# A change to a kernel

A Trainium2 kernel in raw Bass. Each change is traced through the code before it is run; then its result is given, and at the end why.

## The inputs

From the reference program:

~~~python
D_MODEL = 1024
BATCH = 1
SEQ = 256
DEPTH = 1
HEAD_DIM = 64
SCALE = HEAD_DIM ** -0.5
NSA_HEADS = 8
NSA_GROUPS = 2
NSA_HPG = NSA_HEADS // NSA_GROUPS
CMP_LEN = 32
CMP_STRIDE = 16
CMP_HIDDEN = 128
SEL_BLOCK = 64
SEL_TOPN = 8
WINDOW = 256
WIN_QBLOCK = 128
MOBA_HEADS = 4
MOBA_BLOCK = 256
MOBA_TOPK = 3
MEM_LEN = 256
MEM_HEADS = 4
GATHER_QCHUNK = 32
N_BRANCHES = 3
D_FF = -(-8 * D_MODEL // (3 * 256)) * 256
REL_BUCKETS = 32
REL_MAX_DIST = 128
N_BIAS_HEADS = NSA_HEADS + MOBA_HEADS
RMS_EPS = 1e-6
NEG_INF = -1e30
FORCE_SCORE = 1e4
NSA_Q_W = NSA_HEADS * HEAD_DIM
NSA_KV_W = NSA_GROUPS * HEAD_DIM
NSA_GATE_W = NSA_HEADS * 3
MOBA_W = MOBA_HEADS * HEAD_DIM
MEM_W = MEM_HEADS * HEAD_DIM
SPLIT_SIZES = (NSA_Q_W,) + (NSA_KV_W,) * 6 + (NSA_GATE_W,) + (MOBA_W,) * 3 + (MEM_W,) + (D_MODEL,) * N_BRANCHES
IN_WIDTH = sum(SPLIT_SIZES)
kernel_name = 'hybrid_nsa_moba_memory_block'
_drawn_inputs = setup_inputs
def setup_inputs(seed: int = 0) -> dict:
    key = jax.random.key(seed)
    ks = jax.random.split(key, 24)
    def nrm(k, shape, scale):
        return jax.random.normal(k, shape, jnp.float32) * scale
    def gain(k):
        return 1.0 + 0.05 * jax.random.normal(k, (DEPTH, D_MODEL), jnp.float32)
    return {
        'x': nrm(ks[0], (BATCH, SEQ, D_MODEL), 1.0),
        'mem': nrm(ks[1], (BATCH, MEM_LEN, D_MODEL), 1.0),
        'rel_bias': nrm(ks[2], (REL_BUCKETS, N_BIAS_HEADS), 0.1),
        'pre_mix_g': gain(ks[3]),
        'mem_norm_g': gain(ks[4]),
        'post_mix_g': gain(ks[5]),
        'w_in': nrm(ks[6], (DEPTH, D_MODEL, IN_WIDTH), D_MODEL ** -0.5),
        'cmp_pos_k': nrm(ks[7], (DEPTH, CMP_LEN, HEAD_DIM), 0.02),
        'cmp_w1_k': nrm(ks[8], (DEPTH, CMP_LEN * HEAD_DIM, CMP_HIDDEN), (CMP_LEN * HEAD_DIM) ** -0.5),
        'cmp_w2_k': nrm(ks[9], (DEPTH, CMP_HIDDEN, HEAD_DIM), CMP_HIDDEN ** -0.5),
        'cmp_pos_v': nrm(ks[10], (DEPTH, CMP_LEN, HEAD_DIM), 0.02),
        'cmp_w1_v': nrm(ks[11], (DEPTH, CMP_LEN * HEAD_DIM, CMP_HIDDEN), (CMP_LEN * HEAD_DIM) ** -0.5),
        'cmp_w2_v': nrm(ks[12], (DEPTH, CMP_HIDDEN, HEAD_DIM), CMP_HIDDEN ** -0.5),
        'w_mem_kv': nrm(ks[13], (DEPTH, D_MODEL, 2 * MEM_W), D_MODEL ** -0.5),
        'w_nsa_o': nrm(ks[14], (DEPTH, NSA_Q_W, D_MODEL), NSA_Q_W ** -0.5),
        'w_moba_o': nrm(ks[15], (DEPTH, MOBA_W, D_MODEL), MOBA_W ** -0.5),
        'w_mem_o': nrm(ks[16], (DEPTH, MEM_W, D_MODEL), MEM_W ** -0.5),
        'w_mix_out': nrm(ks[17], (DEPTH, D_MODEL, D_MODEL), D_MODEL ** -0.5),
        'pre_ffn_g': gain(ks[18]),
        'post_ffn_g': gain(ks[19]),
        'w_ffn_gate': nrm(ks[20], (DEPTH, D_MODEL, D_FF), D_MODEL ** -0.5),
        'w_ffn_up': nrm(ks[21], (DEPTH, D_MODEL, D_FF), D_MODEL ** -0.5),
        'w_ffn_down': nrm(ks[22], (DEPTH, D_FF, D_MODEL), D_FF ** -0.5),
    }
def setup_inputs(seed=0):
    import zlib
    import numpy as np
    out = dict(_drawn_inputs(seed))
    spreads = {}
    factors = {'mem_norm_g': 2.885, 'cmp_pos_k': 64.0, 'cmp_pos_v': 14.984, 'rel_bias': 3.505}
    for name, (base, spread) in spreads.items():
        noise = np.random.default_rng([zlib.crc32(name.encode()), seed]).standard_normal(out[name].shape)
        drawn = base * np.exp(spread * noise) if base else spread * noise
        out[name] = __import__('jax').numpy.asarray(drawn.astype(out[name].dtype))
    for name, factor in factors.items():
        out[name] = (out[name] * factor).astype(out[name].dtype)
    return out
~~~

## The kernel

This version passes the check below. Parts that the changes do not touch are left out, as marked.

~~~python
from contextlib import ExitStack
import concourse.bass as bass
from concourse import mybir
F32 = mybir.dt.float32
F32R = mybir.dt.float32r
ALU = mybir.AluOpType
ACT = mybir.ActivationFunctionType
AX = mybir.AxisListType.X
P = 128
SEQ = 256
TILES = SEQ // P
D = 1024
KD = D // P
HD = 64
SCALE = HD ** -0.5
NSA_H, GROUPS, HPG = 8, 2, 4
MOBA_H, MEM_H = 4, 4
BIAS_H = NSA_H + MOBA_H
CMP_LEN, CMP_STRIDE, CMP_HID = 32, 16, 128
NCMP = (SEQ - CMP_LEN) // CMP_STRIDE + 1
PAIRS = CMP_LEN // 2
BUCKETS, MAX_DIST = 32, 128
D_FF = 2816
KF = D_FF // P
EPS = 1e-6
MASKED = -1e30
C_Q, C_KC, C_VC, C_KS, C_VS, C_KW, C_VW, C_GN = 0, 512, 640, 768, 896, 1024, 1152, 1280
C_QM, C_KM, C_VM, C_QX, C_GATES = 1304, 1560, 1816, 2072, 2328
ATT_W = C_GATES
SLICE = 512
ATT_TAIL = ATT_W - 4 * SLICE
RAW, SUBS = 4, 4
AHEAD = SUBS - 1
B_ATT, B_MEMKV, B_TAIL, B_GATE, B_MOBA, B_GATE_MEM, B_MEM, B_NSA, B_MIX, B_GU, B_DOWN = 0, 4, 5, 6, 10, 12, 14, 16, 18, 20, 31
GU_BLOCKS, GU_W = 11, 256
U_GU, U_DOWN = 32, 54
UNITS = U_DOWN + 2 * KF // 4
V_GATE, V_MOBA, V_GATE_MEM, V_MEM, V_NSA, V_MIX, V_GU, V_DOWN = 24, 40, 42, 50, 52, 56, 2 * U_GU, 2 * U_DOWN
JOBS = 24
Q_NSA, Q_MOBA, Q_MEM, Q_HEADS = 0, 8, 12, 16
K_MEM, K_SEL, K_WIN, K_MOBA, K_HEADS = 0, 4, 6, 8, 12
QK_BATCHES = [("q", Q_NSA, 1, 4), ("q", Q_NSA + 2, 1, 4), ("compress", 0, 0, 0), ("k", K_SEL, 2, 1),
              ("q", Q_MOBA, 2, 1), ("k", K_MOBA, 2, 1), ("k", K_MEM, 2, 1), ("q", Q_MEM, 2, 1)]
QK_COMPRESS, QK_LAST = 2, 7
G_W, MASK_W = 384, 127
G_ROOM = 32
def job_plan():
    jobs = []
    for m in range(MOBA_H):
        jobs.append(("moba", m, Q_MOBA + m, K_MOBA + m, NSA_H + m))
    for m in range(MEM_H):
        jobs.append(("mem", m, Q_MEM + m, K_MEM + m, None))
    for h in range(NSA_H):
        for kind, first in (("sel", K_SEL), ("win", K_WIN)):
            jobs.append((kind, h, Q_NSA + h, first + h // HPG, h))
    return jobs
def pair_of(job):
    return job // 2 if job < 8 else 4 + (job - 8) // 4
def ends_pair(job):
    return job % 2 == 1 if job < 8 else (job - 8) % 4 == 3
CMP_SLOT = 4
def t_count(job):
    return job + 1 if job < CMP_SLOT - 1 else job + 2
def look_ahead(n):
    return AHEAD - 1 if n < 6 else AHEAD
def build_layer(nc, a, out, g_scratch):
    jobs = job_plan()
    xf = a["x"][0].rearrange("(t p) d -> p t d", p=P)
    memf = a["mem"][0].rearrange("(t p) d -> p t d", p=P)
    gxt, memt = a["gx"], a["memt"].rearrange("(k p) n -> p k n", p=P)
    outf = out[0].rearrange("(t p) d -> p t d", p=P)
    def rows(name):
        return a[name][0].rearrange("(k p) n -> p k n", p=P)
    w_in, w_memkv = rows("w_in"), rows("w_mem_kv")
    w_nsa, w_moba, w_mem, w_mix = rows("w_nsa_o"), rows("w_moba_o"), rows("w_mem_o"), rows("w_mix_out")
    w_gate, w_up, w_down = rows("w_ffn_gate"), rows("w_ffn_up"), rows("w_ffn_down")
    with ExitStack() as ctx:
        def sb(name, shape, dt=F32, stack=ctx):
            return stack.enter_context(nc.sbuf_tensor(name, shape, dt))
        def psum(name, shape):
            return ctx.enter_context(nc.psum_tensor(name, shape, F32))
        def sem(name):
            return ctx.enter_context(nc.semaphore(name))
# ... lines 84 to 111 left out
        with ExitStack() as s:
            pat = sb("pat", [P, TILES, 4 * SLICE], F32, s)
            pct = sb("pct", [P, GROUPS, SEQ], F32, s)
            kvm = sb("kvm", [P, TILES, 2 * 256], F32, s)
            with ExitStack() as early:
                x0 = sb("x0", [P, TILES, D], F32, early)
            qst = sb("qst", [P, Q_HEADS, SEQ], F32R, s)
            khh = sb("khh", [P, K_HEADS, SEQ], F32R, s)
            klo = sb("klo", [P, K_HEADS, SEQ], F32R, s)
            tb = sb("tb", [P, BIAS_H, 256], F32, s)
            tbc = sb("tbc", [P, TILES, NSA_H, 16], F32, s)
            with ExitStack() as early:
                rel = sb("rel", [BUCKETS, BIAS_H], F32, early)
                onehot = sb("onehot", [BUCKETS, SEQ], F32, early)
                grow = sb("grow", [BIAS_H, G_W], F32, early)
            with ExitStack() as early:
                kvc = sb("kvc", [P, 2, SEQ], F32, early)
                hx = sb("hx", [P, 3, 4 * NCMP], F32, early)
                hidk = sb("hidk", [P, GROUPS * NCMP], F32, early)
                hidv = sb("hidv", [P, GROUPS, HPG, 32], F32, early)
                gcmp = sb("gcmp", [P, 2, PAIRS, GROUPS * NCMP], F32, early)
            sx = sb("sx", [P, 2, 512], F32, s)
            pts = sb("pts", [P, 2, 512], F32, s)
            post = sb("post", [P, 2, CMP_LEN], F32, s)
            c_km = C_KM - SLICE
            pcz = pat[:, :, c_km:c_km + GROUPS * HPG * 32].rearrange("p t (g i c) -> p t g i c", g=GROUPS, i=HPG)
            w2k = sb("w2k", [CMP_HID, 2, HD], F32, s)
            w2v = sb("w2v", [CMP_HID, HD], F32, s)
            ckeys = sb("ckeys", [P, GROUPS, 2, 16], F32R, s)
            vcz = pat[:, :, 0:HPG * HD].rearrange("p g (i d) -> p g i d", i=HPG)
            xc = sb("xc", [P, TILES, NSA_H, 16], F32, s)
            cst = sb("cst", [P, 4, TILES * NSA_H], F32, s)
            gsig = sb("gsig", [P, TILES, 3 * NSA_H], F32, s)
            jst = sb("jst", [P, 5, JOBS, TILES], F32, s)
        with late:
            ah = sb("ah", [P, KF, SEQ], F32R, late)
            al = sb("al", [P, KF, SEQ], F32R, late)
            yb = sb("yb", [P, TILES, D], F32, late)
            tmp = sb("tmp", [P, TILES, SLICE], F32, late)
            silu = sb("silu", [P, TILES, GU_W], F32, late)
            act_tok = sb("act_tok", [P, TILES, GU_W], F32, late)
            xs = sb("xs", [P, TILES, D], F32, late)
            gpost = sb("gpost", [P, D], F32, late)
        acc = psum("acc", [P, 2, TILES, 512])
        sbank = psum("sbank", [P, 2, 512])
        ptb = psum("ptb", [P, 512])
        ob = psum("ob", [P, 512])
        quad = [sbank[:, 0], sbank[:, 1], ptb[:], ob[:]]
        loaded = [sem(f"loaded{i}") for i in range(RAW)]
        hi_done = sem("hi_done")
# ... lines 162 to 178 left out
        tbc_done = sem("tbc_done")
        qk_pe, qk_hi, qk_ev = sem("qk_pe"), sem("qk_hi"), [sem("qk_ev0"), sem("qk_ev1")]
        cmp_g, cmp_pe, cmp_dve, cmp_act = sem("cmp_g"), sem("cmp_pe"), sem("cmp_dve"), sem("cmp_act")
        s_done, x_done, e_done, r_done, p_done = (sem("s_done"), sem("x_done"), sem("e_done"), sem("r_done"),
                                                  sem("p_done"))
        t_done, te_done, pv_done = sem("t_done"), sem("te_done"), sem("pv_done")
        oh_done, ol_done = sem("oh_done"), sem("ol_done")
        silu_done, prod_done, at_done, ah_done, al_done = (sem("silu_done"), sem("prod_done"), sem("at_done"),
                                                           sem("ah_done"), sem("al_done"))
# ... lines 188 to 191 left out
        def width(v):
            return ATT_TAIL if v // 4 == B_TAIL else SLICE
        def pat_col(c):
            return c - SLICE if c >= SLICE else 3 * SLICE + c
        def prob_cols(kind, t):
            if kind == "mem":
                return 256 * t, 256 * t + 256
            return (0, 128) if t == 0 else (128, 384)
        def stacked(beta, side):
            kind, first, step, second = QK_BATCHES[beta]
            h0 = first + second * side
            return slice(h0, h0 + step + 1, step)
        def qk_bank(beta):
            bank = ob[:] if beta == QK_LAST else sbank[:, beta % 2]
            return bank.rearrange("p (a n) -> p a n", a=2)
        def half_rows(side):
            return slice(HD * side, HD * side + HD)
        def pair_queries(dst, src):
            return (dst.rearrange("p (i g d) -> p g i d", g=GROUPS, i=HPG),
                    src.rearrange("p (g i d) -> p g i d", g=GROUPS, i=HPG))
        @block.sync
        def _(sp):
            def free_slot(u):
                if isinstance(u, int) and u < RAW:
                    return
                sp.wait_ge(lo_done, 2 * (u - RAW) + 3)
            def unit(u, slot, parts):
                free_slot(u)
                for dst, src in parts:
                    sp.dma_start(dst, src).then_inc(loaded[slot], 32 // len(parts))
            def plain(u, src, k0, c0, w=SLICE):
                unit(u, u % RAW, [(raw[:, u % RAW, :, 0:w], src[:, k0:k0 + 4, c0:c0 + w])])
            def x_columns(k0, k1):
                return slice(G_ROOM + SEQ * k0, G_ROOM + SEQ * k1)
# ... lines 226 to 234 left out
            def projection(b):
                w, c, width = (w_memkv, 0, SLICE) if b == B_MEMKV else \
                    (w_in, SLICE * min(b, B_MEMKV), ATT_TAIL if b == B_TAIL else SLICE)
                for half in range(2):
                    plain(2 * b + half, w, 4 * half, c, width)
# ... lines 240 to 265 left out
            def gate_up(i, j):
                for half in range(2):
                    u, slot = U_GU + 2 * i + half, (2 * j + half) % RAW
                    unit(u, slot, [(raw[:, slot, :, GU_W * c:GU_W * c + GU_W],
                                    w[:, 4 * half:4 * half + 4, bass.ds(i * GU_W, GU_W)])
                                   for c, w in enumerate((w_gate, w_up))])
# ... lines 272 to 289 left out
        def _(pool):
# ... lines 291 to 297 left out
            nc.gpsimd.memset(hidv[:], 0.0).then_inc(zeroed, 1)
            pool.wait_ge(mm_done, 4)
            for kv, name in enumerate(("cmp_w1_k", "cmp_w1_v")):
                nc.gpsimd.dma_start(w1[:, kv], a[name][0].rearrange("(j p) n -> p j n", p=P)).then_inc(cmpd, 16)
            for rep in range(2):
                nc.gpsimd.dma_start(w2k[:, rep, :], a["cmp_w2_k"][0]).then_inc(cmpd, 16)
            nc.gpsimd.dma_start(w2v[:], a["cmp_w2_v"][0]).then_inc(cmpd, 16)
            pool.wait_ge(posd, 16)
            pool.wait_ge(qk_ev[0], 2)
            pool.wait_ge(zeroed, 4)
            pieces = 0
            for kv in range(2):
                for g in range(GROUPS):
                    for jj in range(2):
                        src = kvc[HD * g:HD * g + HD, kv, jj:jj + 1]
                        pos = post[HD * g:HD * g + HD, kv, jj:jj + 1]
                        nc.gpsimd.tensor_tensor(
                            gcmp[HD * jj:HD * jj + HD, kv, :, NCMP * g:NCMP * g + NCMP],
                            bass.AP(src.tensor, src.offset, [src.ap[0], [2, PAIRS], [CMP_STRIDE, NCMP]]),
                            bass.AP(pos.tensor, pos.offset, [pos.ap[0], [2, PAIRS], [0, NCMP]]), ALU.add).then_inc(cmp_g, 1)
                        pieces += 1
                        pool.wait_ge(cmp_g, pieces)
            nc.gpsimd.memset(vcz, 0.0).then_inc(zeroed, 1)
            pool.wait_ge(tb_d, 16)
            pool.wait_ge(zeroed, 3)
            for t, seen in ((0, 7), (1, NCMP)):
                src = tb[:, 0:NSA_H, 96 + P * t:97 + P * t]
                nc.gpsimd.tensor_copy(tbc[:, t, :, 0:seen],
                                      bass.AP(src.tensor, src.offset, [src.ap[0], [SEQ, NSA_H], [-CMP_STRIDE, seen]])
                                      ).then_inc(tbc_done, 1)
            pool.wait_ge(qk_pe, QK_LAST - 1)
            nc.gpsimd.memset(pcz, 0.0).then_inc(zeroed, 1)
            for n, (kind, *_r) in enumerate(jobs):
                pool.wait_ge(r_done, n + 1)
                for t in range(TILES):
                    lo, hi = prob_cols(kind, t)
                    ins = nc.gpsimd.tensor_scalar(sx[:, n % 2, lo:hi], sx[:, n % 2, lo:hi], jst[:, 4, n, t:t + 1], 1.0,
                                                  ALU.mult, ALU.mult)
                ins.then_inc(p_done, 1)
            pool.wait_ge(pv_done, JOBS)
            nc.gpsimd.dma_start(xs[:], xf).then_inc(xsd, 16)
            nc.gpsimd.dma_start(gpost[:], bass.AP(a["post_mix_g"].tensor, 0, [[0, P], [1, D]])).then_inc(gpostd, 16)
            for n in range(2):
                for t in range(TILES):
                    pool.wait_ge(ev[t], B_MEM + n + 1)
                    c = slice(SLICE * n, SLICE * n + SLICE)
                    moba, mem = gates[:, t, D:2 * D], gates[:, t, 2 * D:3 * D]
                    nc.gpsimd.tensor_tensor(moba[:, c], moba[:, c], mem[:, c], ALU.add).then_inc(m_done, 1)
            def residual(t):
                y = yb[:, t, SLICE:D]
                pool.wait_ge(ev[t], B_MIX + 2)
                pool.wait_ge(rstd_done, 3 + t)
                nc.gpsimd.tensor_scalar(y, y, rstd[:, 2, t:t + 1], 1.0, ALU.mult, ALU.mult).then_inc(scaled, 1)
                pool.wait_ge(scaled, t + 1)
                nc.gpsimd.tensor_tensor(xs[:, t, SLICE:D], xs[:, t, SLICE:D], y, ALU.add).then_inc(x1_done[1], 1)
            pool.wait_ge(xsd, 16)
            for t in range(TILES):
                residual(t)
            nc.gpsimd.dma_start(gpost[:], bass.AP(a["post_ffn_g"].tensor, 0, [[0, P], [1, D]])).then_inc(gpostd, 16)
        @block.scalar
        def _(act):
# ... lines 359 to 363 left out
            def hi(v, slot, half, w, first_load):
                act.wait_ge(loaded[slot], first_load)
                if not (isinstance(v, int) and v < SUBS):
                    act.wait_ge(mm_done, v - SUBS + 1)
                k = (2 * slot + half) % SUBS
                nc.scalar.activation(wh[:, k, :, 0:w], raw[:, slot, 2 * half:2 * half + 2, 0:w], ACT.Copy).then_inc(hi_done, 1)
            def first_hi(s):
                act.wait_ge(sub0d[s], 16)
                nc.scalar.activation(wh[:, 0, s], raw[:, 0, s], ACT.Copy).then_inc(hi_done, 1)
            def hi_to(v_end):
                while split[0] <= min(v_end, 2 * UNITS - 1):
                    v = split[0]
                    u = v // 2
                    hi(v, u % RAW, v % 2, width(v), 32 * (u // RAW + 1))
                    split[0] += 1
            def wait_block(b, t, v_last):
                if t == 0:
                    act.wait_ge(acc0_done, b + 1)
                else:
                    act.wait_ge(mm_done, v_last + 1)
            def round_hi(r, j):
                act.wait_ge(tp_done, 4 * (r - 2) + j + 1)
                bank = quad[j]
                if r == 3:
                    t, k0 = j // 2, 4 * (j % 2)
                    for kk in range(4):
                        g = 2 * KD + k0 + kk
                        ins = nc.scalar.activation(xh[:, k0 + kk, P * t:P * t + P], bank[:, P * kk:P * kk + P], ACT.Copy,
                                                   scale=gcol[:, g:g + 1])
                    ins.then_inc(th_done, 1)
# ... lines 394 to 398 left out
            def x_hi(k):
                if k in (0, 1, 2, 4):
                    act.wait_ge(xtd[min(k, 3)], 16)
                nc.scalar.activation(xh[:, k], xt0[:, k], ACT.Copy, scale=gcol[:, KD + k:KD + k + 1]).then_inc(xh_done, 1)
            def mem_hi(k):
                nc.scalar.activation(memh[:, k], memt0[:, k], ACT.Copy, scale=gcol[:, k:k + 1]).then_inc(memh_done, 1)
            def roots(i, t0=0, t1=TILES):
                nc.scalar.activation(small[:, 2 * i + t0:2 * i + t1], ssq[:, i, t0:t1], ACT.Sqrt, bias=eps[:],
                                     scale=1.0 / D).then_inc(root_done, 1)
# ... lines 408 to 415 left out
            def squares_of(i, src, t):
                nc.scalar.activation(src[:, t], src[:, t], ACT.Square, accum_out=ssq[:, i, t:t + 1]).then_inc(ssq_done, 1)
# ... lines 418 to 423 left out
            def evac_cols(b):
# ... lines 425 to 434 left out
                if b == B_ATT:
                    dst, src = pair_queries(dst, src)
                nc.scalar.activation(dst, src, ACT.Copy, scale=rstd[:, i, 0:1]).then_inc(ev[0], 1)
            def high_qk(beta):
                act.wait_ge(qk_pe, beta + 1)
                bank = qk_bank(beta)
                for side in range(2):
                    heads = stacked(beta, side)
                    if QK_BATCHES[beta][0] == "q":
                        ins = nc.scalar.activation(qst[half_rows(side), heads, :], bank[half_rows(side)], ACT.Copy)
                    else:
                        for dst_side in range(2):
                            ins = nc.scalar.activation(khh[half_rows(dst_side), heads, :], bank[half_rows(side)], ACT.Copy)
                ins.then_inc(qk_hi, 1)
            evac_cols(0)
# ... lines 450 to 474 left out
            act.wait_ge(ev[1], B_ATT + 3)
            nc.scalar.activation(gsig[:], pat[:, :, pat_col(C_GN):pat_col(C_GN) + 3 * NSA_H], ACT.Tanh,
                    scale=0.5).then_inc(cmp_act, 1)
            evac_cols(4)
            hi_to(23)
            act.wait_ge(cmp_dve, 1)
            nc.scalar.activation(hx[:, 2, :], hx[:, 1, :], ACT.Tanh, scale=0.7978845608028654).then_inc(cmp_act, 1)
            hi_to(24)
            high_qk(6)
            evac_cols(5)
            act.wait_ge(cmp_dve, 4)
            nc.scalar.activation(xc[:, :, :, 0:NCMP], xc[:, :, :, 0:NCMP], ACT.Exp, scale=SCALE).then_inc(cmp_act, 1)
            def evac_gate(b, v_last):
                for t in range(TILES):
                    act.wait_ge(ev[t], b)
                    wait_block(b, t, v_last)
                    c = SLICE * (b - B_GATE) if b < B_MOBA else SLICE * (b - B_GATE_MEM + 4)
                    nc.scalar.activation(gates[:, t, c:c + SLICE], acc[:, b % 2, t], ACT.Tanh,
                                         scale=rstd[:, 4, t:t + 1]).then_inc(ev[t], 1)
            def evac_pt(n):
                act.wait_ge(t_done, t_count(n))
                if n >= 2:
                    act.wait_ge(pv_done, n - 1)
                w = 512 if jobs[n][0] == "mem" else 384
                nc.scalar.activation(pts[:, n % 2, 0:w], ptb[:, 0:w], ACT.Copy).then_inc(te_done, 1)
            def evac_o(n):
                if ends_pair(n):
                    act.wait_ge(pv_done, n + 1)
                    nc.scalar.activation(oh[:, pair_of(n), :], ob[:, 0:256], ACT.Copy).then_inc(oh_done, 1)
            for n in range(JOBS + 2):
                hi_to(V_GATE + n + AHEAD)
                if n == CMP_SLOT:
                    act.wait_ge(t_done, CMP_SLOT)
                    nc.scalar.activation(pct[:], ptb[:], ACT.Copy).then_inc(te_done, 1)
                if n < JOBS:
                    kind = jobs[n][0]
                    act.wait_ge(x_done, n + 1)
                    src = sbank if kind == "mem" else sx
                    if n >= 2:
                        act.wait_ge(t_done, t_count(n - 2))
                    for t in range(TILES):
                        lo, hic = prob_cols(kind, t)
                        ins = nc.scalar.activation(sx[:, n % 2, lo:hic], src[:, n % 2, lo:hic], ACT.Exp,
                                                   bias=jst[:, 1, n, t:t + 1], scale=SCALE,
                                                   accum_out=jst[:, 2, n, t:t + 1])
                    ins.then_inc(e_done, 1)
                if n == 0:
                    high_qk(QK_LAST)
                if 1 <= n <= JOBS:
                    evac_pt(n - 1)
                if n >= 2:
                    evac_o(n - 2)
                if n < 16 and n % 4 == 3:
                    evac_gate(B_GATE + n // 4, V_GATE + n)
                if n in (21, 25):
# ... lines 530 to 537 left out
            def squares(i, n, t, b, v_last):
                wait_block(b, t, v_last)
                if n:
                    act.wait_ge(sq_done, 4 * i + 2)
                nc.scalar.activation(tmp[:, t], acc[:, b % 2, t], ACT.Square,
                        accum_out=part[:, i, n, t:t + 1]).then_inc(sq_done, 1)
# ... lines 544 to 568 left out
            def ffn_hi(i, j, s):
                v = V_GU + AHEAD + s + 4 * i
                vj = AHEAD + s + 4 * j
                hi(v, (vj // 2) % RAW, vj % 2, SLICE, ((V_GU + vj) // 2 // RAW + 1) * 32 + (i - j) * 16)
            def ffn_ah(i):
                act.wait_ge(at_done, i + 1)
                nc.scalar.activation(ah[:, bass.ds(i * 2, 2), :], ptb[:], ACT.Copy).then_inc(ah_done, 1)
            def ffn_act(i, j, first):
                for s in range(4):
                    if not first:
# ... lines 579 to 608 left out
        def _(dve):
            split = [0]
            def lo(v, slot, half, w):
                dve.wait_ge(hi_done, v + 2)
                k = (2 * slot + half) % SUBS
                nc.vector.tensor_tensor(wl[:, k, :, 0:w], raw[:, slot, 2 * half:2 * half + 2, 0:w],
                                        wh[:, k, :, 0:w].bitcast(F32), ALU.subtract).then_inc(lo_done, 1)
            def first_lo(s):
                dve.wait_ge(hi_done, s + 1)
                nc.vector.tensor_tensor(wl[:, 0, s], raw[:, 0, s], wh[:, 0, s].bitcast(F32), ALU.subtract).then_inc(lo_done, 1)
            def lo_to(v_end):
                while split[0] <= min(v_end, 2 * UNITS - 1):
                    v = split[0]
                    lo(v, v // 2 % RAW, v % 2, width(v))
                    split[0] += 1
            chain = [0]
            def link(ins):
                chain[0] += 1
                ins.then_inc(dve_c, 1)
                dve.wait_ge(dve_c, chain[0])
            def wait_block(b, t, v_last):
                if t == 0:
                    dve.wait_ge(acc0_done, b + 1)
                else:
                    dve.wait_ge(mm_done, v_last + 1)
            def round_lo(r, j):
                dve.wait_ge(th_done, 4 * (r - 2) + j + 1)
                bank = quad[j]
                if r == 3:
# ... lines 638 to 641 left out
                                                             gcol[:, 2 * KD + k:2 * KD + k + 1],
                                                             xh[:, k, P * t:P * t + P].bitcast(F32), ALU.mult, ALU.subtract)
                    ins.then_inc(tl_done, 1)
                    return
                for kk in range(2):
                    k = 2 * j + kk
                    ins = nc.vector.scalar_tensor_tensor(xl[:, k, :], bank[:, 256 * kk:256 * kk + 256], 0.5,
                                                         xh[:, k, :].bitcast(F32), ALU.mult, ALU.subtract)
                ins.then_inc(tl_done, 1)
            def x_lo(k):
                dve.wait_ge(xh_done, k + 1)
                nc.vector.scalar_tensor_tensor(xl[:, k], xt0[:, k], gcol[:, KD + k:KD + k + 1], xh[:, k].bitcast(F32),
                                               ALU.mult, ALU.subtract).then_inc(xl_done, 1)
            def mem_lo(k):
                dve.wait_ge(memh_done, k + 1)
                nc.vector.scalar_tensor_tensor(meml[:, k], memt0[:, k], gcol[:, k:k + 1], memh[:, k].bitcast(F32),
                                               ALU.mult, ALU.subtract).then_inc(meml_done, 1)
            nc.vector.memset(eps[:], EPS).then_inc(eps_set, 1)
            def reciprocals(i, slot):
                nc.vector.reciprocal(rstd[:, slot, :], small[:, 2 * i:2 * i + 2]).then_inc(rstd_done, 1)
            for s in range(2):
                x_lo(s)
                first_lo(s)
            split[0] = 1
            for v in range(1, 4):
                x_lo(2 * v)
                x_lo(2 * v + 1)
                lo_to(v)
            dve.wait_ge(bias_row, 1)
            nc.vector.tensor_scalar(grow[:, MASK_W:MASK_W + SEQ], ob[0:BIAS_H, 0:SEQ], 1.0 / SCALE, None,
                                    ALU.mult).then_inc(grow_done, 1)
            nc.vector.memset(grow[:, 0:MASK_W], MASKED / SCALE)
            nc.vector.memset(grow[:, MASK_W + SEQ:G_W], 0.0).then_inc(grow_done, 1)
            def squares_of(i, src, t):
                nc.vector.tensor_tensor_reduce(out=src[:, t], in0=src[:, t], in1=src[:, t], scale=1.0, scalar=0.0, op0=ALU.mult,
                                               op1=ALU.add, accum_out=ssq[:, i, t:t + 1]).then_inc(ssq_done, 1)
            lo_to(6)
# ... lines 679 to 684 left out
            def evac_cols(b):
# ... lines 686 to 688 left out
                if b == B_MEMKV:
                    dst, i, w = kvm[:, 1, :], 0, SLICE
                else:
                    w, c = width(v_last), pat_col(SLICE * min(b, B_MEMKV))
                    dst, i = pat[:, 1, c:c + w], 1
                src = acc[:, b % 2, 1, 0:w]
                if b == B_ATT:
                    dst, src = pair_queries(dst, src)
                nc.vector.tensor_scalar(dst, src, rstd[:, i, 1:2], None, ALU.mult).then_inc(ev[1], 1)
            def low_qk(beta):
                bank = qk_bank(beta)
                if beta == QK_COMPRESS:
                    dve.wait_ge(qk_pe, beta + 1)
                    dve.wait_ge(g_stored, 16)
                    nc.vector.tensor_copy(kvc[:], bank).then_inc(qk_ev[0], 1)
                    return
                dve.wait_ge(qk_hi, beta + 1 if beta < QK_COMPRESS else beta)
                for side in range(2):
                    rows = half_rows(side)
                    heads = stacked(beta, side)
                    if QK_BATCHES[beta][0] == "q":
                        high, dst = qst[rows, heads, :], qst[half_rows(1 - side), heads, :]
                    else:
                        high, dst = khh[rows, heads, :], klo[rows, heads, :]
                    ins = nc.vector.tensor_tensor(dst, bank[rows], high.bitcast(F32), ALU.subtract)
                ins.then_inc(qk_ev[beta % 2], 1)
            evac_cols(0)
            evac_cols(1)
# ... lines 717 to 807 left out
            for n in range(JOBS + 2):
# ... lines 809 to 838 left out
                        nc.vector.tensor_tensor(jst[:, 4, n, :], jst[:, 3, n, :], gview[:, :, h, 1 if kind == "sel" else 2],
                                ALU.mult).then_inc(r_done, 1)
# ... lines 841 to 854 left out
                if n >= 2 and ends_pair(n - 2):
                    p = pair_of(n - 2)
                    dve.wait_ge(oh_done, p + 1)
                    nc.vector.tensor_tensor(ol[:, p, :], ob[:, 0:256], oh[:, p, :].bitcast(F32),
                            ALU.subtract).then_inc(ol_done, 1)
            merge(B_MEM)
            merge(B_MEM + 1)
# ... lines 862 to 869 left out
            def gain(i, n, t, b0):
                dve.wait_ge(sq_done, 4 * i + 2 * n + t + 1)
                nc.vector.tensor_tensor(yb[:, t, SLICE * n:SLICE * n + SLICE], acc[:, (b0 + n) % 2, t],
                                        gpost[:, SLICE * n:SLICE * n + SLICE], ALU.mult).then_inc(ev[t], 1)
            def sum_halves(i, t):
                dve.wait_ge(sq_done, 4 * i + 2 + t + 1)
                nc.vector.tensor_tensor(ssq[:, 2 * i + 2, t:t + 1], part[:, i, 0, t:t + 1], part[:, i, 1, t:t + 1],
                                        ALU.add).then_inc(sum_done, 1)
            def finish(i, t, root_count, slot, signal):
                dve.wait_ge(root_done, root_count)
                c = 2 * (2 * i + 2) + t
                nc.vector.reciprocal(rstd[:, slot, t:t + 1], small[:, c:c + 1]).then_inc(rstd_done, 1)
                dve.wait_ge(rstd_done, root_count)
                for n in range(1 + i):
                    cols = slice(SLICE * n, SLICE * n + SLICE)
                    dve.wait_ge(ev[t], B_MIX + 1 + 2 * i + n)
                    nc.vector.scalar_tensor_tensor(xs[:, t, cols], yb[:, t, cols], rstd[:, slot, t:t + 1], xs[:, t, cols],
                                                   ALU.mult, ALU.add).then_inc(signal[n], 1)
# ... lines 888 to 910 left out
            def ffn_lo(i, j, s):
                vj = AHEAD + s + 4 * j
                lo(V_GU + AHEAD + s + 4 * i, (vj // 2) % RAW, vj % 2, SLICE)
            def ffn_al(i):
                dve.wait_ge(ah_done, i + 1)
                nc.vector.tensor_tensor(al[:, bass.ds(i * 2, 2), :], ptb[:].rearrange("p (k n) -> p k n", k=2),
                                        ah[:, bass.ds(i * 2, 2), :].bitcast(F32), ALU.subtract).then_inc(al_done, 1)
            def ffn_dve(i, j, first):
                for s in range(4):
                    if not first:
                        ffn_lo(i, j, s)
                    if s == 2 and not first:
                        ffn_al(i - 1)
                for t in range(TILES):
                    dve.wait_ge(silu_done, i * 2 + (t + 1))
                    if not first:
                        dve.wait_ge(at_done, i)
                    nc.vector.scalar_tensor_tensor(act_tok[:, t], acc[:, j % 2, t, GU_W:2 * GU_W], rstd[:, 3, t:t + 1],
                                                   silu[:, t], ALU.mult, ALU.mult).then_inc(prod_done, 1)
# ... lines 930 to 946 left out
        def _(pe):
            def product(bank, h, l, k, t, slot, s, w, first, last):
                c = slice(P * t, P * t + P)
                nc.tensor.matmul(bank[:, 0:w], h[:, k, c], wh[:, slot, s, 0:w], start=first, stop=False)
                nc.tensor.matmul(bank[:, 0:w], h[:, k, c], wl[:, slot, s, 0:w], start=False, stop=False)
                return nc.tensor.matmul(bank[:, 0:w], l[:, k, c], wh[:, slot, s, 0:w], start=False, stop=last)
            def sub(v, slot, parity, h, l, k0, w, first, last):
                pe.wait_ge(lo_done, v + 2)
                for t in range(TILES):
                    for s in range(2):
                        ins = product(acc[:, parity, t], h, l, k0 + s, t, slot, s, w,
                                      first and s == 0, last and s == 1)
                    if t == 0 and last:
                        ins.then_inc(acc0_done, 1)
                ins.then_inc(mm_done, 1)
            def free_acc(b):
                if b < 2:
                    return
                for t in range(TILES):
                    pe.wait_ge(ev[t], b - 1)
            def whole_block(b, v0, subs, h, l, k0=0, w=SLICE, ready=None, after=None, first=0):
                free_acc(b)
                for i in range(first, subs):
                    if ready is not None:
                        ready(i)
                    sub(v0 + i, (v0 + i) % SUBS, b % 2, h, l, k0 + 2 * i, w, i == 0, i == subs - 1)
                    for work in (after or {}).get(i, ()):
                        work()
            def first_sub():
                for s in range(2):
                    pe.wait_ge(hi_done, s + 1)
                    for t in range(TILES):
                        nc.tensor.matmul(acc[:, 0, t], xh[:, s, P * t:P * t + P], wh[:, 0, s], start=(s == 0), stop=False)
                    pe.wait_ge(xl_done, s + 1)
                    pe.wait_ge(lo_done, s + 1)
                    for t in range(TILES):
                        nc.tensor.matmul(acc[:, 0, t], xh[:, s, P * t:P * t + P], wl[:, 0, s], start=False, stop=False)
                        ins = nc.tensor.matmul(acc[:, 0, t], xl[:, s, P * t:P * t + P], wh[:, 0, s], start=False, stop=False)
                ins.then_inc(mm_done, 1)
            def by_tiles(b, v0, subs, h, l, k0, ready=None, after=None, first=True):
                for t in range(TILES):
                    for i in range(subs):
# ... lines 989 to 1015 left out
            def relative_bias():
                pe.wait_ge(biasd, 2 * 16)
                nc.tensor.matmul(ob[0:BIAS_H, 0:SEQ], rel[:], onehot[:], start=True, stop=True).then_inc(bias_row, 1)
            def x_ready(i):
                pe.wait_ge(xl_done, 2 * i + 2)
            def mem_ready(i):
                pe.wait_ge(meml_done, 2 * i + 2)
            def qk_batch(beta, blocks_ready, sources):
                for t in range(TILES):
                    pe.wait_ge(ev[t], blocks_ready)
                if beta >= 2:
                    pe.wait_ge(qk_ev[beta % 2], beta // 2)
                if beta == 0:
                    pe.wait_ge(constd, 16)
                if beta == QK_LAST:
                    pe.wait_ge(cmp_dve, 4)
                for i, src in enumerate(sources):
                    for t in range(TILES):
                        ins = nc.tensor.transpose(qk_bank(beta)[:, i, P * t:P * t + P], src(t), ident)
                ins.then_inc(qk_pe, 1)
            def col(c):
                c = pat_col(c)
                return lambda t: pat[:, t, c:c + P]
            def compress_1(part):
                if part == 0:
                    pe.wait_ge(cmp_g, 8)
                    pe.wait_ge(cmpd, 5 * 16)
                steps = [(kv, j) for kv in range(2) for j in range(PAIRS)]
                for kv, j in steps[11 * part:11 * part + 11]:
                    ins = nc.tensor.matmul(ob[:, 2 * NCMP * kv:2 * NCMP * (kv + 1)], w1[:, kv, j, :], gcmp[:, kv, j, :],
                                           start=(j == 0), stop=(j == PAIRS - 1))
                if part == 2:
                    ins.then_inc(cmp_pe, 1)
            def compress_2():
                pe.wait_ge(cmp_dve, 2)
                nc.tensor.matmul(ob[:, 64:64 + 2 * NCMP], w2k[:].rearrange("p r d -> p (r d)"), hidk[:], start=True, stop=True)
                for g in range(GROUPS):
                    ins = nc.tensor.matmul(ob[:, 128 + HD * g:128 + HD * g + HD], hidv[:, g].rearrange("p i c -> p (i c)"), w2v[:],
                                           start=True, stop=True)
                ins.then_inc(cmp_pe, 1)
            def logits(dst, q, t, high, low):
                cols = slice(P * t, P * t + P)
                nc.tensor.matmul(dst, qst[:, q, cols], high, start=True, stop=False)
                return nc.tensor.matmul(dst, qst[:, q, cols], low, start=False, stop=True)
            def compressed_scores(g):
                pe.wait_ge(cmp_dve, 3)
                for h in range(HPG * g, HPG * g + HPG):
                    for t in range(TILES):
                        c = 32 * (HPG * t + h % HPG)
                        ins = nc.tensor.matmul((ob, ptb)[g][:, c:c + 32], qst[:, Q_NSA + h, P * t:P * t + P],
                                               ckeys[:, g].rearrange("p a c -> p (a c)"), start=True, stop=True)
                ins.then_inc(cmp_pe, 1)
            first_sub()
            whole_block(0, 0, 4, xh, xl, ready=x_ready, after={1: [relative_bias]}, first=1)
            whole_block(1, 4, 4, xh, xl)
            whole_block(2, 8, 4, xh, xl, after={0: [lambda: qk_batch(0, 1, [col(C_Q), col(C_Q + P)])],
# ... lines 1072 to 1074 left out
            whole_block(B_MEMKV, 16, 4, memh, meml, ready=mem_ready,
                        after={0: [lambda: qk_batch(4, 4, [col(C_QM), col(C_QM + P)])],
                               1: [lambda: qk_batch(5, 4, [col(C_KM), col(C_KM + P)]), lambda: compress_1(0)],
                               2: [lambda: compress_1(1)],
# ... lines 1079 to 1082 left out
            def scores(n):
                kind, _h, q, k, _bh = jobs[n]
                if n == 0:
                    pe.wait_ge(qk_ev[1], 3)
                    pe.wait_ge(qk_ev[0], 4)
                elif n >= 2:
                    pe.wait_ge(e_done, n - 1)
                for t in range(TILES):
                    c0, c1 = prob_cols(kind, t)
                    ins = logits(sbank[:, n % 2, c0:c1], q, t, khh[:, k, 0:c1 - c0], klo[:, k, 0:c1 - c0])
                ins.then_inc(s_done, 1)
            def turn(n):
                kind = jobs[n][0]
                pe.wait_ge(p_done, n + 1)
                if n:
                    pe.wait_ge(te_done, t_count(n) - 1)
                else:
                    pe.wait_ge(cmp_dve, 4)
                pieces = [(0, 0), (P, P), (2 * P, 2 * P)] if kind != "mem" else [(0, 0), (2 * P, P), (P, 2 * P), (3 * P, 3 * P)]
                for src, dst in pieces:
                    ins = nc.tensor.transpose(ptb[:, dst:dst + P], sx[:, n % 2, src:src + P], ident)
                ins.then_inc(t_done, 1)
            def values(n):
                kind, h = jobs[n][0:2]
                starts = kind != "win"
                ends = kind != "sel"
                if n == 0:
                    pe.wait_ge(qk_ev[1], 4)
                elif ends_pair(n - 1):
                    pe.wait_ge(ol_done, pair_of(n))
                dst = ob[HD * (h % 2):HD * (h % 2) + HD]
                if kind == "sel":
                    g = h // HPG
                    nc.tensor.matmul(dst[:, 0:256], vcz[:, g, h % HPG, :], pct[:, g, :], start=True, stop=False)
                    starts = False
                if kind == "moba":
                    c = pat_col(C_VM + HD * h)
                    v = [pat[:, t, c:c + HD] for t in range(2)]
                elif kind == "mem":
                    v = [kvm[:, t, 256 + HD * h:256 + HD * h + HD] for t in range(2)]
                else:
                    c = pat_col((C_VS if kind == "sel" else C_VW) + HD * (h // HPG))
                    v = [pat[:, t, c:c + HD] for t in range(2)]
                pe.wait_ge(te_done, t_count(n))
                nc.tensor.matmul(dst[:, 0:256], v[0], pts[:, n % 2, 0:256], start=starts, stop=False)
                c0 = 0 if kind == "mem" else P
                nc.tensor.matmul(dst[:, c0:256], v[1], pts[:, n % 2, 256:512 - c0], start=False, stop=ends).then_inc(pv_done, 1)
            for n in range(JOBS + 2):
                if n < JOBS:
                    scores(n)
                if n == CMP_SLOT:
                    pe.wait_ge(cmp_dve, 5)
                    pe.wait_ge(te_done, CMP_SLOT - 1)
                    for g in range(GROUPS):
                        for t in range(TILES):
                            ins = nc.tensor.transpose(ptb[:, 256 * g + P * t:256 * g + P * t + P],
                                                      pcz[:, t, g].rearrange("p i c -> p (i c)"), ident)
                    ins.then_inc(t_done, 1)
                if n in (16, 17):
                    pe.wait_ge(ol_done, 2)
                    whole_block(B_MOBA + n - 16, V_GATE + n, 1, oh, ol, 0)
                else:
                    b, i = divmod(n, 4) if n < 16 else divmod(n - 18, 4)
                    b += B_GATE if n < 16 else B_GATE_MEM
                    if i == 0:
                        free_acc(b)
                    sub(V_GATE + n, n % SUBS, b % 2, xh, xl, 2 * i, SLICE, i == 0, i == 3)
                if n == 0:
                    qk_batch(QK_LAST, 6, [col(C_QX), col(C_QX + P)])
                if 1 <= n <= JOBS:
                    turn(n - 1)
                if n >= 2:
                    values(n - 2)
            def merged_banks(first, count):
                pe.wait_ge(y_done, count)
                for j in (first, first + 1):
                    transpose_bank(2, j, yb)
            def new_x_banks(t):
                for n in range(2):
                    pe.wait_ge(x1_done[n], t + 1)
                    pe.wait_ge(tl_done, 2 * t + n + 1)
                    transpose_bank(3, 2 * t + n, xs)
            pe.wait_ge(ol_done, 4)
            for i in range(2):
                whole_block(B_MEM + i, V_MEM + i, 1, oh, ol, 2)
            for n in range(2):
                v, b = V_NSA + 2 * n, B_NSA + n
                free_acc(b)
                sub(v, v % SUBS, b % 2, oh, ol, 4, SLICE, True, False)
                if n == 0:
                    pe.wait_ge(ol_done, 8)
                else:
                    merged_banks(0, 2)
                sub(v + 1, (v + 1) % SUBS, b % 2, oh, ol, 6, SLICE, False, True)
            whole_block(B_MIX, V_MIX, 4, xh, xl, ready=lambda i: pe.wait_ge(tl_done, i + 1),
                        after={0: [lambda: merged_banks(2, 4)]})
# ... lines 1179 to 1181 left out
            by_tiles(B_GU, V_GU, 4, xh, xl, 0, ready=4, after={(0, 2): [lambda: new_x_banks(1)]})
            def ffn_body(i, j, first):
                if first:
                    free_acc(B_GU + 1)
                else:
                    pe.wait_ge(prod_done, i * 2 - 2)
                for s in range(4):
                    sub(i * 4 + (V_GU + s), s, j, xh, xl, 2 * s, SLICE, s == 0, s == 3)
                    if s == 1:
                        ffn_turn_at(i)
            def ffn_turn_at(i):
                pe.wait_ge(prod_done, i * 2)
                if not isinstance(i, int) or i > 1:
                    pe.wait_ge(al_done, i - 1)
                for kk in range(2):
                    for t in range(TILES):
                        ins = nc.tensor.transpose(ptb[:, 256 * kk + P * t:256 * kk + P * t + P],
                                                  act_tok[:, t, P * kk:P * kk + P], ident)
                ins.then_inc(at_done, 1)
            ffn_body(1, 1, True)
            ffn_body(2, 0, False)
            with nc.tensor.Fori(0, (GU_BLOCKS - 3) // 2) as it:
                for j in range(2):
                    ffn_body(it * 2 + (3 + j), 1 - j, False)
            for n in range(2):
                pe.wait_ge(prod_done, 2 * (GU_BLOCKS - 1 + n))
# ... lines 1208 to 1215 left out
def bucket_onehot():
    import numpy as np
    dist = np.arange(SEQ)
    exact = BUCKETS // 2
    safe = np.maximum(dist, 1).astype(np.float32)
    logd = np.log(safe / np.float32(exact)).astype(np.float32) / np.float32(np.log(MAX_DIST / exact))
    large = np.minimum(exact + (logd * np.float32(BUCKETS - exact)).astype(np.int32), BUCKETS - 1)
    bucket = np.where(dist < exact, dist, large)
    return (bucket[None, :] == np.arange(BUCKETS)[:, None]).astype(np.float32)
NAMES = ["x", "mem", "rel_bias", "pre_mix_g", "mem_norm_g", "post_mix_g", "w_in", "cmp_pos_k", "cmp_w1_k", "cmp_w2_k",
         "cmp_pos_v", "cmp_w1_v", "cmp_w2_v", "w_mem_kv", "w_nsa_o", "w_moba_o", "w_mem_o", "w_mix_out",
         "pre_ffn_g", "post_ffn_g", "w_ffn_gate", "w_ffn_up", "w_ffn_down"]
def kernel(**inputs):
# ... lines 1229 to 1242 left out
    arrays["in_post"] = np.stack([np.tile(np.asarray(inputs[n])[0].T, (2, 1)) for n in ("cmp_pos_k", "cmp_pos_v")], axis=1)
    a = {n[3:]: nc.dram_tensor(n, v.shape, F32, kind="ExternalInput").ap() for n, v in arrays.items()}
    out = nc.dram_tensor("out_0", (1, SEQ, D), F32, kind="ExternalOutput").ap()
    g_scratch = nc.dram_tensor("g_scratch", (BIAS_H, G_W), F32, kind="Internal").ap()
# ... lines 1247 to 1250 left out
~~~

## The check

Each version is built for the chip and then run in the instruction-level simulator with its race detector on. The run must end, and the outputs must be finite and agree with the reference within bounds. A version can fail by a data race, a semaphore race, a deadlock, NaN or inf, wrong values, a read of memory that it has not written, or a refusal by the build. The simulator fills memory that was never written with NaN and refuses most reads of bytes that still belong to an earlier tile.

## Change 1, to the kernel above

~~~diff
--- before.py
+++ after.py
@@ -50,9 +50,10 @@
         jobs.append(("moba", m, Q_MOBA + m, K_MOBA + m, NSA_H + m))
     for m in range(MEM_H):
         jobs.append(("mem", m, Q_MEM + m, K_MEM + m, None))
-    for h in range(NSA_H):
+    for h in range(0, NSA_H, 2):
         for kind, first in (("sel", K_SEL), ("win", K_WIN)):
-            jobs.append((kind, h, Q_NSA + h, first + h // HPG, h))
+            for i in (h, h + 1):
+                jobs.append((kind, i, Q_NSA + i, first + i // HPG, i))
     return jobs
 def pair_of(job):
     return job // 2 if job < 8 else 4 + (job - 8) // 4
@@ -131,13 +132,15 @@
                 hidv = sb("hidv", [P, GROUPS, HPG, 32], F32, early)
                 gcmp = sb("gcmp", [P, 2, PAIRS, GROUPS * NCMP], F32, early)
             sx = sb("sx", [P, 2, 512], F32, s)
-            pts = sb("pts", [P, 2, 512], F32, s)
+            pts = sb("pts", [P, 2, TILES, 256], F32, s)
             post = sb("post", [P, 2, CMP_LEN], F32, s)
             c_km = C_KM - SLICE
             pcz = pat[:, :, c_km:c_km + GROUPS * HPG * 32].rearrange("p t (g i c) -> p t g i c", g=GROUPS, i=HPG)
             w2k = sb("w2k", [CMP_HID, 2, HD], F32, s)
             w2v = sb("w2v", [CMP_HID, HD], F32, s)
             ckeys = sb("ckeys", [P, GROUPS, 2, 16], F32R, s)
+            c_qm, c_qx = C_QM - SLICE, 3 * SLICE + C_QX - 4 * SLICE
+            turned = [pts[:, 0], pts[:, 1], pat[:, :, c_qm:c_qm + 256], pat[:, :, c_qx:c_qx + 256]]
             vcz = pat[:, :, 0:HPG * HD].rearrange("p g (i d) -> p g i d", i=HPG)
             xc = sb("xc", [P, TILES, NSA_H, 16], F32, s)
             cst = sb("cst", [P, 4, TILES * NSA_H], F32, s)
@@ -334,7 +337,7 @@
                     ins = nc.gpsimd.tensor_scalar(sx[:, n % 2, lo:hi], sx[:, n % 2, lo:hi], jst[:, 4, n, t:t + 1], 1.0,
                                                   ALU.mult, ALU.mult)
                 ins.then_inc(p_done, 1)
-            pool.wait_ge(pv_done, JOBS)
+            pool.wait_ge(pv_done, JOBS // 2)
             nc.gpsimd.dma_start(xs[:], xf).then_inc(xsd, 16)
             nc.gpsimd.dma_start(gpost[:], bass.AP(a["post_mix_g"].tensor, 0, [[0, P], [1, D]])).then_inc(gpostd, 16)
             for n in range(2):
@@ -493,13 +496,12 @@
                                          scale=rstd[:, 4, t:t + 1]).then_inc(ev[t], 1)
             def evac_pt(n):
                 act.wait_ge(t_done, t_count(n))
-                if n >= 2:
-                    act.wait_ge(pv_done, n - 1)
-                w = 512 if jobs[n][0] == "mem" else 384
-                nc.scalar.activation(pts[:, n % 2, 0:w], ptb[:, 0:w], ACT.Copy).then_inc(te_done, 1)
+                if n >= 4:
+                    act.wait_ge(pv_done, n // 2 - 1)
+                nc.scalar.activation(turned[n % 4], ptb[:].rearrange("p (t q) -> p t q", t=2), ACT.Copy).then_inc(te_done, 1)
             def evac_o(n):
                 if ends_pair(n):
-                    act.wait_ge(pv_done, n + 1)
+                    act.wait_ge(pv_done, n // 2 + 1)
                     nc.scalar.activation(oh[:, pair_of(n), :], ob[:, 0:256], ACT.Copy).then_inc(oh_done, 1)
             for n in range(JOBS + 2):
                 hi_to(V_GATE + n + AHEAD)
@@ -1102,19 +1104,8 @@
                 for src, dst in pieces:
                     ins = nc.tensor.transpose(ptb[:, dst:dst + P], sx[:, n % 2, src:src + P], ident)
                 ins.then_inc(t_done, 1)
-            def values(n):
+            def value_operands(n):
                 kind, h = jobs[n][0:2]
-                starts = kind != "win"
-                ends = kind != "sel"
-                if n == 0:
-                    pe.wait_ge(qk_ev[1], 4)
-                elif ends_pair(n - 1):
-                    pe.wait_ge(ol_done, pair_of(n))
-                dst = ob[HD * (h % 2):HD * (h % 2) + HD]
-                if kind == "sel":
-                    g = h // HPG
-                    nc.tensor.matmul(dst[:, 0:256], vcz[:, g, h % HPG, :], pct[:, g, :], start=True, stop=False)
-                    starts = False
                 if kind == "moba":
                     c = pat_col(C_VM + HD * h)
                     v = [pat[:, t, c:c + HD] for t in range(2)]
@@ -1123,10 +1114,25 @@
                 else:
                     c = pat_col((C_VS if kind == "sel" else C_VW) + HD * (h // HPG))
                     v = [pat[:, t, c:c + HD] for t in range(2)]
+                c0 = 0 if kind == "mem" else P
+                return [(v[0], turned[n % 4][:, 0], 0), (v[1], turned[n % 4][:, 1, 0:256 - c0], c0)]
+            def values(n):
+                kind = jobs[n][0]
+                if n == 1:
+                    pe.wait_ge(qk_ev[1], 4)
+                elif ends_pair(n - 2):
+                    pe.wait_ge(ol_done, pair_of(n))
                 pe.wait_ge(te_done, t_count(n))
-                nc.tensor.matmul(dst[:, 0:256], v[0], pts[:, n % 2, 0:256], start=starts, stop=False)
-                c0 = 0 if kind == "mem" else P
-                nc.tensor.matmul(dst[:, c0:256], v[1], pts[:, n % 2, 256:512 - c0], start=False, stop=ends).then_inc(pv_done, 1)
+                work = [value_operands(n - 1), value_operands(n)]
+                if kind == "sel":
+                    for w, (_k, h, *_r) in zip(work, jobs[n - 1:n + 1]):
+                        w.insert(0, (vcz[:, h // HPG, h % HPG, :], pct[:, h // HPG, :], 0))
+                for i in range(len(work[0])):
+                    for side in range(2):
+                        v, p, c0 = work[side][i]
+                        ins = nc.tensor.matmul(ob[half_rows(side), c0:256], v, p, start=(i == 0 and kind != "win"),
+                                               stop=(i == len(work[0]) - 1 and kind != "sel"))
+                ins.then_inc(pv_done, 1)
             for n in range(JOBS + 2):
                 if n < JOBS:
                     scores(n)
@@ -1151,7 +1157,7 @@
                     qk_batch(QK_LAST, 6, [col(C_QX), col(C_QX + P)])
                 if 1 <= n <= JOBS:
                     turn(n - 1)
-                if n >= 2:
+                if n >= 3 and n % 2:
                     values(n - 2)
             def merged_banks(first, count):
                 pe.wait_ge(y_done, count)
~~~

### Trace

1. Hunks, in order.
 - `job_plan`: jobs 8..23 become sel h, sel h+1, win h, win h+1, for h=0,2,4,6.
 - `pts` becomes `[P, 2, TILES, 256]`; the bytes are unchanged.
 - `turned` has four slots: two of `pts` and two column ranges of `pat`.
 - Pool waits `pv_done` for `JOBS // 2`.
 - `evac_pt` has a new slot wait and copies all 512 columns of `ptb` for every kind. `evac_o` has a new `pv_done` count.
 - `values` becomes `value_operands` plus a paired `values`: PSUM `ob`, one `pv_done` increment per pair.
 - The PE loop calls `values(n - 2)` for odd n from 3.

2. Job order. Job 8 = sel 0, 9 = sel 1, 10 = win 0, 11 = win 1; 20, 21 = sel 6, 7; 22, 23 = win 6, 7. `pair_of` gives 4 for 8..11 and 7 for 20..23, and `ends_pair` holds at 11 and 23. Heads 2k and 2k+1 still fill the two halves of `oh` pair 4+k. K heads and bias heads come from the job's own tuple. The DVE job body is partly left out; its visible line uses `h` and `kind`, so it follows the tuple.

3. Do the `pat` slots overlap live data? `c_qm` = 1304-512 = 792, so the slot is 792..1048. Gate columns are 768..792 and `pcz` is 1048..1304. `c_qx` = 1536+2072-2048 = 1560, so the slot is 1560..1816. VM sits at 1304..1560; VS at 384..512, VW at 640..768, `vcz` at 0..256. No overlap.

4. Are the old readers finished? QM is read by `qk_batch(4...)`, inside the MEMKV block. QX is read by `qk_batch(QK_LAST...)` at loop 0. The first writes are `evac_pt(2)` and `evac_pt(3)`, after `act.wait_ge(t_done, t_count(n))`, thresholds 3 and 5. Those increments come from later PE transposes, and the Trainium skill's TensorE page says matmuls complete in program order. Both batches waited on `ev[t]`, so the writers of `pat` are ordered too.

5. Slot reuse. `evac_pt(4)` waits `pv_done` 1, which is `values(1)`, jobs 0 and 1; slot 0 was last read by job 0. `evac_pt(5)` also waits 1. `evac_pt(6)` and `(7)` wait 2, covering jobs 2 and 3. `evac_pt(23)` waits 10: the tenth call is `values(19)`, covering job 19 in slot 3. All match.

6. Does the paired order deadlock? Calls occur at n=3,5,...,25, giving jobs 1,3,...,23: twelve increments. At PE loop 3, `turn(2)` needs `te_done` 2, from `evac_pt(1)` in ACT loop 2; `values(1)` also needs 2. ACT loop 3 runs `evac_pt(2)` and then `evac_o(1)`, waiting `pv_done` 1. PE can supply it. At PE loop 5, `values(3)` needs `ol_done` 1, from DVE loop 3. In the middle, `evac_o(11)` at ACT loop 13 waits 6; `values(11)` is call six, at PE loop 13. At the end, `evac_o(23)` waits 12, met at PE loop 25. No cycle appears.

7. Protection of `ob`. `values(1)` waits `qk_ev[1]` 4 for batch 7. `values(9)` tests `ends_pair(7)` and waits `ol_done` 4. `values(11)` tests job 9, which does not end a pair, and accumulates. `values(13)` waits 5. Each overwrite follows DVE's subtraction, which itself follows ACT's copy.

8. Interleaved accumulation groups. Side 0 writes partitions 0..63 and side 1 writes 64..127. The Trainium skill's PSUM page scopes a first-matmul clear to the quadrants written, so the sides do not clear each other. For sel, the inserted `pct` product starts both over columns 0..255; the two `pat` products and the later win products add. For moba, `v[0]` starts all 256 columns and `v[1]` adds at 128..255. `values(9)` waits `te_done` 11, which includes the `pct` copy.

9. Layout. For non-mem, `ptb` 0..255 is key tile 0 and 256..383 is key tile 1 for queries 128..255. Slot `[:, 1, 0:128]` holds the latter and the output is 128..255. For mem, `[:, 1, 0:256]` and c0=0. Both products have matching widths. Operands remain F32 in SBUF, with a PSUM output.

10. Pool's changed wait: twelve increments exist, so 12 is reached only when the last values product completes. The `xs` DMA is not released early. Any wait on `pv_done` in left-out lines cannot be judged.

11. Width of the copy. The old code had `w = 512 if jobs[n][0] == "mem" else 384`. Now `ptb[:].rearrange("p (t q) -> p t q", t=2)` reads 0..511 even for moba. Who wrote 384..511 before `evac_pt(0)`? `turn(0)` has pieces `[(0, 0), (P, P), (2 * P, 2 * P)]`, which end at 384. Earlier, `compressed_scores(1)` writes `ptb` at c = 32*(4t + h%4), at most 224, so 0..255. QK batches use `sbank` and `ob`; `compress_1`, `compress_2` and `relative_bias` use `ob`.

12. Could a quad transpose have filled it? `quad[2]` is `ptb`, but the rounds count from `4 * (r - 2) + j + 1`, and the visible callers are `merged_banks` (round 2) and `new_x_banks` (round 3), both after the job loop. The first visible full write is the CMP_SLOT transpose at loop 4: g=1, t=1 reaches 384..511. It waits `te_done` 3, therefore after `evac_pt(0)`, `(1)` and `(2)`. No printed line writes those 128 columns before these three copies. `transpose_bank` is left out, but its visible calls are late.

13. Does the unwritten data reach a product? Slots 0, 1 and 2 receive it at `[:, 1, 128:256]`, while moba reads only `[:, 1, 0:128]`. Job 4, the first mem job, rewrites slot 0 completely. The result would be numerically right. The access is nevertheless a read by ScalarE of PSUM that nothing has written, filled with NaN by the simulator, copied into SBUF. The check counts such a read as a failure even where no output uses it. From `evac_pt(3)` onward the columns hold stale finite data and are harmless.

14. Weighing. Slot reuse, counts, accumulation halves and `pat` aliases all close. The one fault met is in `evac_pt(0)`, on every schedule: the read of `ptb[:, 384:512]` before any write. The same event could be reported as NaN on the way, but its cause is the unwritten read. The remaining doubt is whether a left-out line fills the bank earlier, or whether the unused columns are tolerated. Forecast: failure at the first job's copy, as a read of never-written memory.

Verdict before the run: it reads memory that it has not written, or goes out of bounds (chance of passing: 30 in 100).

### Result

The version read memory that it had not written, or went out of bounds.

~~~text
RuntimeError: Attempt to read data for psum tensor ptb (id: 3) accessed memory that's partially uninitialized
~~~

## Trying a fix

Steps 11 to 13 found it: the partly uninitialized `ptb` in the message is `evac_pt(0)` reading columns 384..511. A repair must restore the 384-column limit for non-mem jobs; clearing the bank would only hide the needless read.

~~~diff
--- before.py
+++ after.py
@@ -499,5 +499,8 @@
                 if n >= 4:
                     act.wait_ge(pv_done, n // 2 - 1)
-                nc.scalar.activation(turned[n % 4], ptb[:].rearrange("p (t q) -> p t q", t=2), ACT.Copy).then_inc(te_done, 1)
+                for t in range(TILES):
+                    w = 256 if t == 0 or jobs[n][0] == "mem" else P
+                    ins = nc.scalar.activation(turned[n % 4][:, t, 0:w], ptb[:, 256 * t:256 * t + w], ACT.Copy)
+                ins.then_inc(te_done, 1)
             def evac_o(n):
                 if ends_pair(n):
~~~

Non-mem jobs now read only 0..255 and 256..383, which `turn` writes, and fill exactly what `value_operands` reads. `te_done` still rises once per job, on the second of two in-order copies, the pattern `high_qk` already uses. No space is added. The remaining risk is a left-out wait on `pv_done` with an old count, or a race on the `pat` slots; the visible counts and orders close, so passing is likely. Chance of passing: 85 in 100.

The patched version passed the check.

The run confirms that keeping non-mem copies within columns 0..383 removes the refused read, and that no left-out wait on `pv_done` stops the run. The patch cures the fault at the reader and keeps the four slots and the paired values; it gives up the single copy per job, since each job's turned probabilities now take two activations. The limit did not have to be restored for the check's sake, as the text before the run says: writing columns 384..511 of `ptb` before the first copy would also meet the rule, but it would leave a copy of columns that no product reads. The run does not prove the `pat` slots or the new counts separately, and the patched version was not run on a chip.

## Why change 1 failed

The deciding rule is the stated check: a ScalarE copy that reads memory never written fails the version, whether or not an output uses the bytes. Before the change, `w = 512 if jobs[n][0] == "mem" else 384` kept each copy to what `turn` had written for that kind of job. By this code only the checker objects: a chip would copy leftover PSUM bytes that no product reads (not run).

The trace in hindsight. The forecast was right. Steps 11 and 12 decided it, and both hold; step 13 rightly confined the effect to columns that no product reads. Recounted: twelve `values` calls, at n = 3 to 25; `evac_pt(23)` waits 10; the `pat` slots are 792..1048 and 1560..1816. Step 12 leaned on the left-out `transpose_bank`, steps 2 and 10 on left-out lines. The result settles both doubts of step 14: nothing had filled all of those columns earlier, and unused columns are not tolerated. The patched version keeps the slots, the counts and the pairing, and its pass supports steps 3 to 10 in the simulator.

To carry over. When a change replaces a kind-dependent copy width by one full-width copy, compare the columns that each kind's copy reads with those written before that copy, starting with the very first trip, even where no product uses the tail.
